# A change to a kernel

A Trainium2 kernel in raw Bass. Each change is traced through the code before it is run; then its result is given, and at the end why.

## The inputs

From the reference program:

~~~python
D_MODEL = 1024
BATCH = 1
SEQ = 1024
DEPTH = 1
D_CONV = D_MODEL
CONV_K = 3
HEAD_DIM = 64
N_HEADS = 16
N_KV_HEADS = 4
GROUP = N_HEADS // N_KV_HEADS
D_ATTN = N_HEADS * HEAD_DIM
D_KV = N_KV_HEADS * HEAD_DIM
WINDOW = 128
BLOCK = 128
ROT_DIM = HEAD_DIM // 4
ROPE_THETA = 500000.0
ATTN_SCALE = 1.0 / math.sqrt(HEAD_DIM)
NEG_INF = -1e30
D_FF = ((8 * D_MODEL // 3 + 255) // 256) * 256
EPS = 1e-5
IN_WIDTHS = (D_CONV, D_CONV, D_CONV, D_ATTN, D_KV, D_KV, D_MODEL, D_MODEL)
N_IN = sum(IN_WIDTHS)
SPLIT_POINTS = tuple(int(v) for v in np.cumsum(IN_WIDTHS)[:-1])
kernel_name = "hybrid_gated_conv_swa_sink_block"
_drawn_inputs = setup_inputs
def setup_inputs(seed: int = 0) -> dict:
    key = jax.random.key(seed)
    ks = jax.random.split(key, 13)
    f32 = jnp.float32
    def w(k, shape, fan_in):
        return jax.random.normal(k, shape, f32) * (fan_in ** -0.5)
    def gain(k, shape):
        return 1.0 + 0.05 * jax.random.normal(k, shape, f32)
    return {
        "x": jax.random.normal(ks[0], (BATCH, SEQ, D_MODEL), f32),
        "g_mix": gain(ks[1], (DEPTH, D_MODEL)),
        "w_in": w(ks[2], (DEPTH, D_MODEL, N_IN), D_MODEL),
        "conv_w": w(ks[3], (DEPTH, CONV_K, D_CONV), CONV_K),
        "attn_sinks": 0.5 * jax.random.normal(ks[4], (DEPTH, N_HEADS), f32),
        "w_conv_out": w(ks[5], (DEPTH, D_CONV, D_MODEL), D_CONV),
        "w_attn_out": w(ks[6], (DEPTH, D_ATTN, D_MODEL), D_ATTN),
        "w_o": w(ks[7], (DEPTH, D_MODEL, D_MODEL), D_MODEL),
        "g_ffn": gain(ks[8], (DEPTH, D_MODEL)),
        "w_gate_up": w(ks[9], (DEPTH, D_MODEL, 2 * D_FF), D_MODEL),
        "w_down": w(ks[10], (DEPTH, D_FF, D_MODEL), D_FF),
        "g_final": gain(ks[11], (D_MODEL,)),
    }
def setup_inputs(seed=0):
    import zlib
    import numpy as np
    out = dict(_drawn_inputs(seed))
    spreads = {}
    factors = {'attn_sinks': 8.0}
    for name, (base, spread) in spreads.items():
        noise = np.random.default_rng([zlib.crc32(name.encode()), seed]).standard_normal(out[name].shape)
        drawn = base * np.exp(spread * noise) if base else spread * noise
        out[name] = __import__('jax').numpy.asarray(drawn.astype(out[name].dtype))
    for name, factor in factors.items():
        out[name] = (out[name] * factor).astype(out[name].dtype)
    return out
~~~

## The kernel

This version passes the check below. Parts that the changes do not touch are left out, as marked.

~~~python
from contextlib import ExitStack, contextmanager
import numpy as np
import concourse.bass as bass
from concourse import mybir
F32 = mybir.dt.float32
F32R = mybir.dt.float32r
U8 = mybir.dt.uint8
ALU = mybir.AluOpType
ACT = mybir.ActivationFunctionType
AX = mybir.AxisListType
P = 128
D = 1024
S = 1024
KT = D // P
HALF = 512
HEAD = 64
N_HEADS = 16
N_KV = 4
GROUP = N_HEADS // N_KV
PAIRS = N_KV // 2
NB = S // P
UNITS = PAIRS * NB
D_FF = ((8 * D // 3 + 255) // 256) * 256
FT = D_FF // P
CHUNKS = (8, 8, 6)
ROT = HEAD // 4
SCALE = float(HEAD) ** -0.5
EPS = 1e-5
NEG = -1e30
T_V = 0
T_K = T_V + PAIRS
T_Q = T_K + PAIRS
T_GATE = T_Q + KT
T_CONV = T_GATE + 2 * KT
T_CO = T_CONV + 3 * KT
T_AO = T_CO + KT
T_WO = T_AO + KT
T_UP = []
T_DOWN = []
# ... lines 40 to 44 left out
TILES = _t
assert sum(CHUNKS) == FT and TILES % 2 == 0
PIECES = ((0, 512), (512, 768), (768, 1024))
RECIP = 256
X_LOADS = ((0, 1), (1, 2), (2, 3), (3, 4), (4, 6), (6, 8))
def x_load_of(k):
    return next(i for i, (a, b) in enumerate(X_LOADS) if a <= k < b)
@contextmanager
def by_two(engine, first, last):
    with engine.Fori(0, (last - first) // 2) as i:
        yield i * 2 + first
def block_kernel(nc, x_t, w_stream, gains, conv_w, sinks, out_t, consts, gate_scratch):
    with ExitStack() as ctx:
        def sb(name, shape, dt=F32):
            return ctx.enter_context(nc.sbuf_tensor(name, shape, dt))
        def sem(name):
            return ctx.enter_context(nc.semaphore(name))
        def psum(name, shape):
            return ctx.enter_context(nc.psum_tensor(name, shape, F32))
        w_raw = [sb(f"w_raw{i}", [P, KT * P]) for i in range(2)]
        w_hi = [sb(f"w_hi{i}", [P, KT * P], F32R) for i in range(2)]
        w_lo = [sb(f"w_lo{i}", [P, KT * P], F32R) for i in range(2)]
        h_at = nc.sbuf_base
        h_hi = sb("h_hi", [P, KT, S], F32R)
        h_lo = sb("h_lo", [P, KT, S], F32R)
# ... lines 70 to 72 left out
        work_a = sb("work_a", [P, S])
        work_b_at = nc.sbuf_base
        work_b = sb("work_b", [P, S + 8])
        work_c_at = nc.sbuf_base
        work_c = sb("work_c", [P, S])
        ident = sb("ident", [P, P])
        mean_w = sb("mean_w", [P, P], F32R)
        keep_cur = sb("keep_cur", [P, P])
        take_cur = sb("take_cur", [P, GROUP * P], U8)
        bias_table = sb("bias_table", [P, 2 * UNITS + 1])
        prev_bias = sb("prev_bias", [P, 1])
        zero = sb("zero", [P, 1])
        gain = sb("gain", [P, 3 * KT])
        taps = sb("taps", [P, 3 * KT])
        sink = sb("sink", [P, 2 * UNITS * GROUP])
        eps = sb("eps", [P, 1])
        row_max = sb("row_max", [P, GROUP])
        top = sb("top", [P, GROUP])
        neg_max = sb("neg_max", [P, GROUP])
        sink_arg = sb("sink_arg", [P, GROUP])
        sink_exp = sb("sink_exp", [P, GROUP])
        exp_sum = sb("exp_sum", [P, GROUP])
        denom = sb("denom", [P, GROUP])
        inv_denom = sb("inv_denom", [P, GROUP])
        with ExitStack() as attention_only:
            def asb(name, shape, dt=F32):
                return attention_only.enter_context(nc.sbuf_tensor(name, shape, dt))
            rope_cos = asb("rope_cos", [P, S])
            rope_sin = asb("rope_sin", [P, S])
            keys = asb("keys", [P, (UNITS + 1) * P])
            values = asb("values", [P, (UNITS + 1) * P])
            with ExitStack() as before_attention:
                v_feature = [before_attention.enter_context(nc.sbuf_tensor(f"v_feature{i}", [P, S], F32))
                             for i in range(PAIRS)]
            q_hi = [asb(f"q_hi{i}", [P, GROUP * P], F32R) for i in range(2)]
            q_lo = [asb(f"q_lo{i}", [P, GROUP * P], F32R) for i in range(2)]
            k_hi = [asb(f"k_hi{i}", [P, 2 * P], F32R) for i in range(2)]
            k_lo = [asb(f"k_lo{i}", [P, 2 * P], F32R) for i in range(2)]
            v_both = [asb(f"v_both{i}", [P, 2, 2, 2, HEAD], F32R) for i in range(2)]
            scores = asb("scores", [P, GROUP, P])
            of_lo = asb("of_lo", [P, GROUP * P])
            prob = asb("prob", [P, GROUP, P])
            pt_cur = asb("pt_cur", [P, GROUP, P])
            pt_prev = asb("pt_prev", [P, GROUP, P])
            pt_hi = [asb(f"pt_hi{i}", [P, GROUP * P], F32R) for i in range(2)]
            pt_lo = [asb(f"pt_lo{i}", [P, GROUP * P], F32R) for i in range(2)]
        c_hi = sb("c_hi", [P, KT, S], F32R)
        c_lo = sb("c_lo", [P, KT, S], F32R)
        ssq_hi = nc.alloc_sbuf_tensor_at("ssq_hi", [P, S], F32R, offset=work_b_at)
        ssq_lo = nc.alloc_sbuf_tensor_at("ssq_lo", [P, S], F32R, offset=work_c_at)
        WD_COLS = CHUNKS[-1] * P
        wd_hi = nc.alloc_sbuf_tensor_at("wd_hi", [P, KT - 2, WD_COLS], F32R, offset=h_at)
        wd_lo = nc.alloc_sbuf_tensor_at("wd_lo", [P, KT - 2, WD_COLS], F32R, offset=h_at + KT * S * 4)
        slot_ps = [psum(f"slot_ps{i}", [P, S]) for i in range(2)]
        scores_ps = psum("scores_ps", [P, S])
        spare_ps = psum("spare_ps", [P, S])
        turn_ps = spare_ps[:, 0:GROUP * P]
        attn_ps = spare_ps[:, GROUP * P:2 * GROUP * P]
        def feature_tile(kt):
            pair, head = kt // GROUP, kt % GROUP
            v = m[:].rearrange("p (a b t q) -> p a b t q", a=PAIRS, b=NB, t=GROUP)
            return v[:, pair, :, head, :]
        def blocks(ap):
            return ap.rearrange("p (b q) -> p b q", b=NB)
        def residual(n):
            return m[:, n * S:(n + 1) * S]
# ... lines 139 to 146 left out
        raw_hi = sem("raw_hi")
        weights_split = sem("weights_split")
# ... lines 149 to 158 left out
        mean_done = sem("mean_done")
        rms_ready = sem("rms_ready")
        rstd_ready = sem("rstd_ready")
        rstd_sq_ready = sem("rstd_sq_ready")
        swapped = sem("swapped")
        cos_part = sem("cos_part")
        sin_part = sem("sin_part")
        roped = sem("roped")
        v_turned = sem("v_turned")
        v_stored = sem("v_stored")
        unit_hi = sem("unit_hi")
        unit_lo = sem("unit_lo")
        scores_done = sem("scores_done")
        mask_ready = sem("mask_ready")
        bias_set = sem("bias_set")
        prev_copied = sem("prev_copied")
        scores_merged = sem("scores_merged")
        max_ready = sem("max_ready")
        top_ready = sem("top_ready")
        shift_ready = sem("shift_ready")
        sink_arg_ready = sem("sink_arg_ready")
        exp_done = sem("exp_done")
        denom_ready = sem("denom_ready")
        inv_ready = sem("inv_ready")
        probs_ready = sem("probs_ready")
# ... lines 184 to 189 left out
        attn_stored = sem("attn_stored")
        gate_tanh = sem("gate_tanh")
        gate_stored = [sem(f"gate_stored{i}") for i in range(2)]
        gate_loaded = [sem(f"gate_loaded{i}") for i in range(2)]
        conv_tap = sem("conv_tap")
        conv_gated = sem("conv_gated")
        branches_added = sem("branches_added")
        x_reloaded = [sem(f"x_reloaded{i}") for i in range(2)]
        silu_tanh = sem("silu_tanh")
        silu_gate = sem("silu_gate")
        ffn_act = sem("ffn_act")
        y_scaled = sem("y_scaled")
        out_dve = sem("out_dve")
        out_pool = sem("out_pool")
        out_stored = sem("out_stored")
        N_CONSTS = len(consts) + 2
        FIRST_PARTS = 4
        FIRST_COLS = KT * P // FIRST_PARTS
        POOL_OUT = 3
        LAST_PIECE = len(PIECES) - 1
        def scaled_by_pool(p, n):
            return p < LAST_PIECE or n >= KT - POOL_OUT
        def pool_scaled_before(p, n):
            return p * KT + (n if p < LAST_PIECE else n - (KT - POOL_OUT))
        def rstd_count(p):
            return 2 + PIECES[p][1] // RECIP
        gate_buf = [work_b, work_c]
        square_buf = [work_a, work_b]
        reload_buf = [work_a, work_b]
        final_ps = slot_ps + [spare_ps]
        def final_square(i, width):
            return work_a[:, i % 2 * HALF:i % 2 * HALF + width]
        block = ctx.enter_context(nc.Block())
        @block.sync
        def _(sp):
            def load_weights(t_expr, slot, count):
                if count is not None:
                    sp.wait_ge(weights_split, count - 2)
                sp.dma_start(w_raw[slot][:], w_stream[bass.ds(t_expr, 1), :, :].rearrange("a p n -> (a p) n")
                             ).then_inc(raw_loaded[slot], 16)
            def load_x(i):
                a, b = X_LOADS[i]
                sp.dma_start(m[:, a * S:b * S].rearrange("p (k s) -> p k s", s=S),
                             x_t[a:b].rearrange("k p s -> p k s")).then_inc(x_loaded[i], 16)
            def load_first_weights(t, cols, done):
                sp.dma_start(w_raw[t][:, cols], w_stream[t][:, cols]).then_inc(done[t], 16)
            sp.dma_start(gain[:], gains).then_inc(gains_loaded, 16)
            load_first_weights(0, slice(0, FIRST_COLS), first_loaded)
            load_x(0)
            load_first_weights(1, slice(0, FIRST_COLS), first_loaded)
            load_x(1)
            load_x(2)
            load_first_weights(0, slice(FIRST_COLS, KT * P), raw_loaded)
            load_first_weights(1, slice(FIRST_COLS, KT * P), raw_loaded)
            for i in range(3, len(X_LOADS)):
                load_x(i)
            for t in (2, 3):
                sp.wait_ge(first_split, 2 * (FIRST_PARTS - 1) + t - 1)
                load_weights(t, t % 2, None)
            for dst, src in ((taps, conv_w), (sink, sinks), (ident, consts["ident"]),
                             (keep_cur, consts["keep_cur"]),
                             (prob[:, 0, :], consts["take_cur"]), (bias_table, consts["bias_table"]),
                             (rope_cos, consts["rope_cos"]), (rope_sin, consts["rope_sin"])):
                sp.dma_start(dst[:], src).then_inc(consts_loaded, 16)
            with by_two(sp, 4, T_GATE + 4) as t:
                for j in range(2):
                    load_weights(t + j, j, t + (j - 1))
            with by_two(sp, T_GATE + 4, T_CONV + 4) as t:
                for j in range(2):
                    load_weights(t + j, j, t + (j - 1))
                    sp.wait_ge(gate_tanh, t + (j - (T_GATE + 3)))
                    sp.dma_start(gate_scratch[bass.ds(t + (j - (T_GATE + 4)), 1), :, :].rearrange("a p n -> (a p) n"),
                                 gate_buf[j][:, 0:S]).then_inc(gate_stored[j], 16)
            with by_two(sp, T_CONV + 4, T_CO + 2) as t:
                for j in range(2):
                    load_weights(t + j, j, t + (j - 1))
            for i in range(2):
                sp.wait_ge(gate_stored[i], 16 * KT)
            sp.wait_ge(conv_gated, KT)
            sp.wait_ge(conv_tap, 3 * KT)
            def reload(j, t, n, source, done):
                sp.wait_ge(psum_read, t - 1)
                sp.dma_start(reload_buf[j][:, 0:S], source[bass.ds(n, 1), :, :].rearrange("a p n -> (a p) n")
                             ).then_inc(done[j], 16)
                load_weights(t + 2, j, t + 1)
            with by_two(sp, 0, 2 * KT) as n:
                for j in range(2):
                    reload(j, n + (T_CO + j), n + j, gate_scratch, gate_loaded)
            with by_two(sp, 0, KT) as n:
                for j in range(2):
                    reload(j, n + (T_WO + j), n + j, x_t, x_reloaded)
            with by_two(sp, T_UP[0] + 2, TILES) as t:
                for j in range(2):
                    load_weights(t + j, j, t + (j - 1))
            for p, (a, b) in enumerate(PIECES):
                for n in range(KT):
                    if scaled_by_pool(p, n):
                        sp.wait_ge(out_pool, pool_scaled_before(p, n) + 1)
                    else:
                        sp.wait_ge(out_dve, n + 1)
                    sp.dma_start(out_t[n][:, a:b], residual(n)[:, a:b]).then_inc(out_stored, 16)
            sp.wait_ge(out_stored, 16 * KT * len(PIECES))
        @block.gpsimd
        def _(pool):
            pool.memset(zero[:], 0.0).then_inc(setup_done, 1)
            pool.memset(mean_w[:].bitcast(F32), 1.0 / D).then_inc(setup_done, 1)
            pool.memset(eps[:], EPS).then_inc(setup_done, 1)
            pool.memset(keys[:, 0:P], 0.0).then_inc(setup_done, 1)
            pool.memset(values[:, 0:P], 0.0).then_inc(setup_done, 1)
            def split(slot, loads, t_plus_1, cols=KT * P):
                pool.wait_ge(raw_loaded[slot], loads)
                pool.wait_ge(tile_done, t_plus_1 - 2)
                hi, lo, raw = w_hi[slot][:, 0:cols], w_lo[slot][:, 0:cols], w_raw[slot][:, 0:cols]
                nc.gpsimd.tensor_tensor(hi, raw, zero[:].to_broadcast([P, cols]), ALU.add).then_inc(raw_hi, 1)
                pool.wait_ge(raw_hi, t_plus_1 - 2)
                nc.gpsimd.tensor_tensor(lo, raw, hi.bitcast(F32), ALU.subtract).then_inc(weights_split, 1)
            pool.wait_ge(setup_done, 1)
            for i in range(FIRST_PARTS):
                for t in range(2):
                    pool.wait_ge((first_loaded if i == 0 else raw_loaded)[t], 16)
                    part = slice(i * FIRST_COLS, (i + 1) * FIRST_COLS)
                    hi, lo, raw = w_hi[t][:, part], w_lo[t][:, part], w_raw[t][:, part]
                    nc.gpsimd.tensor_tensor(hi, raw, zero[:].to_broadcast([P, FIRST_COLS]),
                                            ALU.add).then_inc(first_hi, 1)
                    pool.wait_ge(first_hi, 2 * i + t + 1)
                    nc.gpsimd.tensor_tensor(lo, raw, hi.bitcast(F32), ALU.subtract).then_inc(first_split, 1)
            with pool.Fori(1, T_GATE // 2) as i:
                for j in range(2):
                    split(j, i * 16 + 16, i * 2 + (j + 1))
            def split_unit(n, par):
                v = values[:, bass.ds(n * P, 2 * P)].rearrange("p (x d) -> p x d", d=HEAD)
                v_by_head = [v_both[par][:, :, :, i, :].rearrange("p b h d -> p (b h) d") for i in range(2)]
                for i, (lo, whole, hi) in enumerate((
                        (q_lo[par][:], m[:, bass.ds(n * (GROUP * P), GROUP * P)], q_hi[par][:]),
                        (k_lo[par][:], keys[:, bass.ds(n * P, 2 * P)], k_hi[par][:]),
                        (v_by_head[1], v, v_by_head[0]))):
                    pool.wait_ge(unit_hi, n * 3 + (i + 1))
                    nc.gpsimd.tensor_tensor(lo, whole, hi.bitcast(F32), ALU.subtract).then_inc(unit_lo, 1)
            split_unit(0, 0)
            split(0, 8 * T_GATE + 16, T_GATE + 1)
            with by_two(pool, 0, UNITS - 2) as n:
                for j in range(2):
                    split(1 - j, n * 8 + (8 * T_GATE + 16 * (j + 1)), n + (T_GATE + j + 2))
                    split_unit(n + (j + 1), 1 - j)
            split(1, 8 * (T_CONV - 2) + 16, T_CONV)
            split_unit(UNITS - 1, 1)
            with pool.Fori(T_CONV // 2, T_DOWN[-1] // 2) as i:
                for j in range(2):
                    split(j, i * 16 + 16, i * 2 + (j + 1))
            for j in range(2):
                split(j, 8 * T_DOWN[-1] + 16, T_DOWN[-1] + j + 1, cols=WD_COLS)
            pool.wait_ge(tile_done, T_DOWN[-1])
            for n in range(2, KT):
                t = T_DOWN[-1] + n
                hi, lo, raw = wd_hi[:, n - 2, :], wd_lo[:, n - 2, :], w_raw[t % 2][:, 0:WD_COLS]
                pool.wait_ge(raw_loaded[t % 2], 16 * (t // 2 + 1))
                nc.gpsimd.tensor_tensor(hi, raw, zero[:].to_broadcast([P, WD_COLS]), ALU.add).then_inc(raw_hi, 1)
                pool.wait_ge(raw_hi, t - 1)
                nc.gpsimd.tensor_tensor(lo, raw, hi.bitcast(F32), ALU.subtract).then_inc(weights_split, 1)
            for p, (a, b) in enumerate(PIECES):
                pool.wait_ge(rstd_ready, rstd_count(p))
                for n in range(KT):
                    if scaled_by_pool(p, n):
                        pool.wait_ge(y_scaled, p * KT + n + 1)
                        y = residual(n)[:, a:b]
                        nc.gpsimd.tensor_tensor(y, y, rstd[:, a:b], ALU.mult).then_inc(out_pool, 1)
        @block.tensor
        def _(pe):
            def k_step(ps, slot, rhs, k, start, stop, halves=(0, 1), ready=None):
                for i, (w, r) in enumerate(((w_hi, rhs[0]), (w_lo, rhs[0]), (w_hi, rhs[1]))):
                    if ready is not None and i != 1:
                        pe.wait_ge(ready[i // 2], ready[2] + k + 1)
                    for s in halves:
                        cols = slice(s * HALF, (s + 1) * HALF)
                        last = nc.tensor.matmul(ps[:, cols], w[slot][:, k * P:(k + 1) * P],
                                                r[:, k, cols], start=(start and i == 0),
                                                stop=(stop and i == 2))
                return last
            def product(slot, rhs, k_tiles=KT, halves=(0, 1), ready=None, between=None, ps=None):
                ps = slot_ps[slot] if ps is None else ps
                for k in range(k_tiles):
                    last = k_step(ps, slot, rhs, k, k == 0, k == k_tiles - 1, halves, ready)
                    if between is not None and k in between:
                        between[k]()
                return last
            def slot_free(t_minus_1):
                pe.wait_ge(psum_read, t_minus_1)
            def tile(t, slot, rhs, **how):
                pe.wait_ge(weights_split, t + (-1))
                if "ps" not in how:
                    slot_free(t + (-1))
                product(slot, rhs, **how).then_inc(tile_done, 1)
            def tiles(first, last, rhs, k_tiles=KT, ready=None):
                with by_two(pe, first, last) as t:
                    tile(t, 0, rhs, k_tiles=k_tiles, ready=ready)
                    tile(t + 1, 1, rhs, k_tiles=k_tiles)
            def mean_square(n, pieces=((0, HALF), (HALF, S))):
                pe.wait_ge(ssq_split, 2 * n)
                for a, b in pieces:
                    cols = slice(a, b)
                    nc.tensor.matmul(scores_ps[:, cols], mean_w[:], ssq_hi[:, cols], start=True, stop=False)
                    last = nc.tensor.matmul(scores_ps[:, cols], mean_w[:], ssq_lo[:, cols],
                                            start=False, stop=True)
                last.then_inc(mean_done, 1)
            def turn_values(i):
                pe.wait_ge(psum_read, T_V + i + 1)
                if i:
                    pe.wait_ge(v_stored, i)
                else:
                    pe.wait_ge(psum_read, 4)
                for b in range(NB):
                    last = nc.tensor.transpose(scores_ps[:, b * P:(b + 1) * P],
                                               v_feature[i][:, b * P:(b + 1) * P], ident[:])
                last.then_inc(v_turned, 1)
            H = (h_hi, h_lo)
            C = (c_hi, c_lo)
# ... lines 406 to 413 left out
                    last.then_inc(tile_done, 1)
            tile(2, 0, H, ps=spare_ps, between={4: lambda: mean_square(1)})
            pe.wait_ge(rms_ready, 1)
            tile(3, 1, H, ps=scores_ps)
            tile(4, 0, H)
            pe.wait_ge(consts_loaded, 16 * N_CONSTS)
            tile(5, 1, H, between={0: lambda: turn_values(0), 4: lambda: turn_values(1)})
            tiles(6, T_GATE - 2, H)
            tile(T_GATE - 2, 0, H)
            def score(n, par, h):
                u = n * 2 + h
                if h == 0:
                    pe.wait_ge(unit_hi, n * 3 + 2)
                    pe.wait_ge(unit_lo, n * 3 + 2)
                if not isinstance(u, int) or u > 0:
                    pe.wait_ge(scores_merged, u)
                rows = slice(h * HEAD, (h + 1) * HEAD)
                for t in range(GROUP):
                    dst = scores_ps[:, t * 2 * P:(t + 1) * 2 * P]
                    q_cols = slice(t * P, (t + 1) * P)
                    for i, (q, k) in enumerate(((q_hi, k_hi), (q_lo, k_hi), (q_hi, k_lo))):
                        last = nc.tensor.matmul(dst, q[par][rows, q_cols], k[par][rows, :],
                                                start=(i == 0), stop=(i == 2))
                last.then_inc(scores_done, 1)
            def turn_probs(u):
                pe.wait_ge(probs_ready, u + 1)
                if not isinstance(u, int) or u > 0:
                    pe.wait_ge(pt_masked, u * 2)
                for t in range(GROUP):
                    last = nc.tensor.transpose(turn_ps[:, t * P:(t + 1) * P], prob[:, t, :], ident[:])
                last.then_inc(probs_turned, 1)
            def weigh_values(par, h, u):
                pe.wait_ge(pt_hi_ready, u * 2 + 2)
                pe.wait_ge(pt_lo_ready, u * 2 + 2)
                if not isinstance(u, int) or u > 0:
                    pe.wait_ge(attn_stored, u)
                n = 0
                for pt_of, v_block in ((0, 1), (1, 0)):
                    v = v_both[par][:, v_block, h].rearrange("p a d -> p (a d)")
                    for p in (pt_hi, pt_lo):
                        last = nc.tensor.matmul(attn_ps, v, p[pt_of][:], start=(n == 0), stop=(n == 3))
                        n += 1
                last.then_inc(pv_done, 1)
            def attention_step(n, par, h, first_unit=False):
                u = n * 2 + h
                if not (first_unit and h == 0):
                    score(n, par, h)
                if not first_unit:
                    if h == 0:
                        pe.wait_ge(unit_hi, n * 3)
                        pe.wait_ge(unit_lo, n * 3)
                    weigh_values(1 - par, h, u - 2)
                if not (first_unit and h == 0):
                    turn_probs(u - 1)
                if h == 0:
                    pe.wait_ge(weights_split, n + (T_GATE - 1))
                    slot_free(n + (T_GATE - 1))
                done = product(par, H, halves=(h,))
                if h == 1:
                    done.then_inc(tile_done, 1)
            tile(T_GATE - 1, 1, H, between={3: lambda: score(0, 0, 0)})
            for n in range(2):
                for h in range(2):
                    attention_step(n, n, h, first_unit=(n == 0))
            with by_two(pe, 2, UNITS) as n:
                for par in range(2):
                    for h in range(2):
                        attention_step(n + par, par, h)
            pe.wait_ge(unit_hi, 3 * UNITS)
            pe.wait_ge(unit_lo, 3 * UNITS)
            weigh_values(1, 0, 2 * UNITS - 2)
            turn_probs(2 * UNITS - 1)
            tile(T_CONV, 0, H)
            weigh_values(1, 1, 2 * UNITS - 1)
            tile(T_CONV + 1, 1, H)
            tiles(T_CONV + 2, T_CO, H)
            tiles(T_CO, T_AO, C, ready=(c_hi_ready, c_lo_ready, 0))
            tiles(T_AO, T_WO, H, ready=(h_hi_ready, h_lo_ready, KT))
            tiles(T_WO, T_UP[0], C, ready=(c_hi_ready, c_lo_ready, KT))
            c_base = 2 * KT
            for c, width in enumerate(CHUNKS):
                if c == 0:
                    tile(T_UP[0], 0, H, ready=(h_hi_ready, h_lo_ready, 2 * KT))
                    tile(T_UP[0] + 1, 1, H, between={3: lambda: mean_square(2)})
                    pe.wait_ge(attn_stored, 2 * UNITS)
                    tile(T_UP[0] + 2, 0, H, ps=spare_ps)
                    tile(T_UP[0] + 3, 1, H)
# ... lines 501 to 506 left out
            def down(i, k_tiles):
                (a, b), n = PIECES[i // KT], i % KT
                hi, lo = (w_hi[n], w_lo[n]) if n < 2 else (wd_hi[:, n - 2, :], wd_lo[:, n - 2, :])
                for k in k_tiles:
                    rows = slice(k * P, (k + 1) * P)
                    for j, (w, c) in enumerate(((hi, c_hi), (hi, c_lo), (lo, c_hi))):
                        last = nc.tensor.matmul(final_ps[i % 3][:, a:b], w[:, rows], c[:, k, a:b],
                                                start=(k == 0 and j == 0), stop=(k == width - 1 and j == 2))
                return last
            for i in range(2):
# ... lines 517 to 526 left out
            for i in range(2, KT * len(PIECES)):
# ... lines 528 to 531 left out
                p, n = i // KT, i % KT
                if p > 0 and n == 1:
                    mean_square(2 + p, (PIECES[p - 1],))
            mean_square(3 + LAST_PIECE, (PIECES[-1],))
        @block.scalar
        def _(act):
            def copy(dst, src, done):
                return nc.scalar.activation(dst, src, ACT.Copy).then_inc(done, 1)
            act.wait_ge(setup_done, 5)
            copy(inv_denom[:, 0:1], zero[:], table_loaded)
            act.wait_ge(gains_loaded, 16)
            for k in range(KT):
# ... lines 544 to 546 left out
            def rms(n):
                act.wait_ge(square_added, n * KT)
                copy(ssq_hi[:], rstd_sq[:], ssq_split)
                act.wait_ge(mean_done, n)
                nc.scalar.activation(rstd[:], scores_ps[:], ACT.Sqrt, bias=eps[:]).then_inc(rms_ready, 1)
            for k in range(KT):
                if k >= 2:
                    act.wait_ge(square_added, k - 1)
                nc.scalar.activation(square_buf[k % 2][:, 0:S], residual(k), ACT.Square
                                     ).then_inc(square_ready, 1)
            rms(1)
            for i in range(PAIRS):
                act.wait_ge(v_turned, i + 1)
                copy(values[:, P + i * S:P + (i + 1) * S], scores_ps[:], v_stored)
            def split_qk(n, par):
                copy(q_hi[par][:], m[:, bass.ds(n * (GROUP * P), GROUP * P)], unit_hi)
                copy(k_hi[par][:], keys[:, bass.ds(n * P, 2 * P)], unit_hi)
            def split_v(n, par, first=False):
                if not first:
                    act.wait_ge(pv_done, n * 2 + (-2))
                copy(v_both[par][:, :, :, 0, :].rearrange("p b h d -> p (b h) d"),
                     values[:, bass.ds(n * P, 2 * P)].rearrange("p (x d) -> p x d", d=HEAD), unit_hi)
            act.wait_ge(mask_ready, 1)
            def softmax(u, before_exp=None):
                act.wait_ge(scores_done, u + 1)
                if not isinstance(u, int) or u > 0:
                    act.wait_ge(exp_done, u * (GROUP + 1))
                act.wait_ge(bias_set, u + 1)
                by_head = scores_ps[:].rearrange("p (t w k) -> p t w k", t=GROUP, w=2)
                nc.scalar.activation(scores[:], by_head[:, :, 0, :], ACT.Identity,
                                     bias=prev_bias[:]).then_inc(prev_copied, 1)
                if before_exp is not None:
                    before_exp()
                act.wait_ge(shift_ready, u + 1)
                if not isinstance(u, int) or u > 0:
                    act.wait_ge(probs_turned, u)
                    act.wait_ge(denom_ready, u)
                for t in range(GROUP):
                    nc.scalar.activation(prob[:, t, :], scores[:, t, :], ACT.Exp, bias=neg_max[:, t:t + 1],
                                         scale=SCALE, accum_out=exp_sum[:, t:t + 1]).then_inc(exp_done, 1)
                act.wait_ge(sink_arg_ready, u + 1)
                nc.scalar.activation(sink_exp[:], sink_arg[:], ACT.Exp).then_inc(exp_done, 1)
            def move_lo(u):
                act.wait_ge(pv_done, u + 1)
                if not isinstance(u, int) or u > 0:
                    act.wait_ge(attn_stored, u)
                copy(of_lo[0:HEAD, :], attn_ps[HEAD:2 * HEAD, :], lo_moved)
            def pt_high(u):
                if not isinstance(u, int) or u > 0:
                    act.wait_ge(pv_done, u)
                for i, pt in enumerate((pt_cur, pt_prev)):
                    act.wait_ge(pt_masked, u * 2 + (i + 1))
                    copy(pt_hi[i][:], pt[:].rearrange("p t q -> p (t q)"), pt_hi_ready)
            def gate(n, par, first):
                act.wait_ge(psum_read, n + (T_GATE + 1))
                if not first:
                    act.wait_ge(gate_stored[par], n * 8 + (-8 * par))
                nc.scalar.activation(gate_buf[par][:, 0:S], work_a[:], ACT.Tanh, scale=0.5
                                     ).then_inc(gate_tanh, 1)
            def step(n, par, h, first=False, second=False, last=False):
                u = n * 2 + h
                def for_others():
                    if not (isinstance(n, int) and n == 0):
                        move_lo(u - 2)
                    if h == 0 and not last:
                        split_qk(n + 1, 1 - par)
                    if h == 1 and not last:
                        split_v(n + 1, 1 - par, first=(isinstance(n, int) and n == 0))
                    if h == 1 and not (isinstance(n, int) and n == 0):
                        gate(n - 1, 1 - par, first=second)
                softmax(u, before_exp=for_others)
                if not first:
                    pt_high(u - 1)
            act.wait_ge(roped, PAIRS + GROUP)
            act.wait_ge(v_stored, PAIRS)
            split_qk(0, 0)
            split_v(0, 0, first=True)
            for n in range(4):
                for h in range(2):
                    if (n, h) == (0, 1):
                        act.wait_ge(roped, PAIRS + KT)
                    step(n, n % 2, h, first=(n == 0 and h == 0), second=(n in (1, 2)))
            with by_two(act, 4, UNITS - 2) as n:
                for par in range(2):
                    for h in range(2):
                        step(n + par, par, h)
            for n in (UNITS - 2, UNITS - 1):
                for h in range(2):
                    step(n, n % 2, h, last=(n == UNITS - 1))
            move_lo(2 * UNITS - 2)
            pt_high(2 * UNITS - 1)
            gate(UNITS - 1, 1, first=False)
            move_lo(2 * UNITS - 1)
            with act.Fori(0, KT) as f:
                act.wait_ge(conv_gated, f + 1)
                copy(c_hi[:, bass.ds(f, 1), :].rearrange("p a s -> p (a s)"), work_c[:], c_hi_ready)
            act.wait_ge(tile_done, T_CO)
            act.wait_ge(attn_stored, 2 * UNITS)
            for n in range(KT):
                copy(blocks(h_hi[:, n, :]), feature_tile(n), h_hi_ready)
            with act.Fori(0, KT) as n:
                act.wait_ge(branches_added, n + 1)
                copy(c_hi[:, bass.ds(n, 1), :].rearrange("p a s -> p (a s)"), work_c[:], c_hi_ready)
            for n in range(KT):
                act.wait_ge(psum_read, T_WO + n + 1)
# ... lines 652 to 665 left out
            def final_rms(p):
                a, b = PIECES[p]
                act.wait_ge(mean_done, 3 + p)
                nc.scalar.activation(rstd[:, a:b], scores_ps[:, a:b], ACT.Sqrt, bias=eps[:]
                                     ).then_inc(rms_ready, 1)
# ... lines 671 to 688 left out
        def _(dve):
            V = nc.vector
            def leave_psum(out, in1, t_plus_1, slot, ps=None):
                dve.wait_ge(tile_done, t_plus_1)
                V.tensor_tensor(out, (ps or slot_ps[slot])[:], in1, ALU.mult).then_inc(psum_read, 1)
            def lo_half(out, whole, hi, done):
                return V.tensor_tensor(out, whole, hi.bitcast(F32), ALU.subtract).then_inc(done, 1)
            def add_square(k, n, src):
                dve.wait_ge(square_ready, n * KT + k + 1)
                if k == 0:
                    V.tensor_copy(rstd_sq[:], src).then_inc(square_added, 1)
                else:
                    dve.wait_ge(square_added, n * KT + k)
                    V.tensor_tensor(rstd_sq[:], rstd_sq[:], src, ALU.add).then_inc(square_added, 1)
            def norm(n):
                if n > 1:
                    dve.wait_ge(ssq_split, 2 * n - 1)
                    lo_half(ssq_lo[:], rstd_sq[:], ssq_hi[:], ssq_split)
                dve.wait_ge(rms_ready, n)
                V.reciprocal(rstd[:], rstd[:]).then_inc(rstd_ready, 1)
                dve.wait_ge(rstd_ready, n)
# ... lines 710 to 731 left out
            swap = [i ^ (ROT // 2) if i < ROT else i for i in range(32)]
            def rope(i, t_plus_1, slot, dst, first=False, ps=None):
                leave_psum(work_a[:], rstd[:], t_plus_1, slot, ps)
                if not first:
# ... lines 736 to 744 left out
                if len(dst.shape) == 3:
                    c, b = blocks(c), blocks(b)
                V.tensor_tensor(dst, c, b, ALU.add).then_inc(roped, 1)
            for i in range(PAIRS):
                rope(i, T_K + i + 1, i % 2, keys[:, P + i * S:P + (i + 1) * S], first=(i == 0),
                     ps=(spare_ps, scores_ps)[i])
            def rope_q(i):
                rope(PAIRS + i, T_Q + i + 1, i % 2, feature_tile(i))
# ... lines 753 to 771 left out
            def end_softmax(u):
                dve.wait_ge(exp_done, u * (GROUP + 1) + (GROUP + 1))
                V.tensor_tensor(denom[:], exp_sum[:], sink_exp[:], ALU.add).then_inc(denom_ready, 1)
                dve.wait_ge(denom_ready, u + 1)
                V.reciprocal(inv_denom[:], denom[:]).then_inc(inv_ready, 1)
                dve.wait_ge(inv_ready, u + 1)
                V.tensor_tensor(prob[:], prob[:], inv_denom[:].unsqueeze(2).to_broadcast([P, GROUP, P]),
                                ALU.mult).then_inc(probs_ready, 1)
            def mask_probs(u, first=False):
                dve.wait_ge(probs_turned, u + 1)
                if not first:
                    dve.wait_ge(pt_lo_ready, u * 2)
                by_head = turn_ps.rearrange("p (t q) -> p t q", t=GROUP)
                V.tensor_tensor(pt_cur[:], by_head, keep_cur[:].unsqueeze(1).to_broadcast([P, GROUP, P]),
                                ALU.mult).then_inc(pt_masked, 1)
                dve.wait_ge(pt_masked, u * 2 + 1)
                V.tensor_tensor(pt_prev[:], by_head, pt_cur[:], ALU.subtract).then_inc(pt_masked, 1)
            def pt_low(u):
                for i, pt in enumerate((pt_cur, pt_prev)):
                    dve.wait_ge(pt_hi_ready, u * 2 + (i + 1))
                    lo_half(pt_lo[i][:], pt[:].rearrange("p t q -> p (t q)"), pt_hi[i][:], pt_lo_ready)
            def store_attention(n, h, u):
                rows = slice(h * HEAD, (h + 1) * HEAD)
                dve.wait_ge(pv_done, u + 1)
                dve.wait_ge(lo_moved, u + 1)
                V.tensor_tensor(m[rows, bass.ds(n * (GROUP * P), GROUP * P)], attn_ps[0:HEAD, :],
                                of_lo[0:HEAD, :], ALU.add).then_inc(attn_stored, 1)
            def gate(n, par, first=False):
                if not first:
                    dve.wait_ge(gate_tanh, n)
                leave_psum(work_a[:], rstd[:], n + (T_GATE + 1), par)
            def step(n, par, h, first=0):
                u = n * 2 + h
                begin_softmax(u)
                if first != 1:
                    mask_probs(u - 1, first=(first == 2))
                if not first:
                    store_attention(n - 1, h, u - 2)
                end_softmax(u)
                if first != 1:
                    pt_low(u - 1)
                if h == 0 and first != 1:
                    gate(n - 1, 1 - par, first=(isinstance(n, int) and n == 1))
# ... lines 815 to 832 left out
            padded = work_b
            dve.wait_ge(gate_tanh, UNITS)
            dve.wait_ge(gate_stored[0], 16 * KT)
            dve.wait_ge(gate_stored[1], 16 * KT)
            V.memset(padded[:, 0:2], 0.0).then_inc(setup_done, 1)
            def conv(f, slot):
# ... lines 839 to 928 left out
            def final_rstd(p, a):
                dve.wait_ge(rms_ready, 3 + p)
                V.reciprocal(rstd[:, a:a + RECIP], rstd[:, a:a + RECIP]).then_inc(rstd_ready, 1)
# ... lines 932 to 976 left out
    def cols(w, first, n):
        v = w[:, first:first + n * P].reshape(-1, P, n, P)
        return v.transpose(2, 1, 0, 3)
# ... lines 980 to 997 left out
def kernel(x, g_mix, w_in, conv_w, attn_sinks, w_conv_out, w_attn_out, w_o, g_ffn, w_gate_up,
# ... lines 999 to 1015 left out
    def dram(name, a):
        return nc.dram_tensor(name, a.shape, mybir.dt.from_np(a.dtype), kind="ExternalInput").ap()
    aps = {name: dram(name, a) for name, a in arrays.items()}
    const_aps = {name: dram("const_" + name, a) for name, a in consts.items()}
    out_t = nc.dram_tensor("out_t", (KT, P, S), F32, kind="ExternalOutput").ap()
    scratch = nc.dram_tensor("gate_scratch", (2 * KT, P, S), F32, kind="Internal").ap()
# ... lines 1022 to 1028 left out
~~~

## The check

Each version is built for the chip and then run in the instruction-level simulator with its race detector on. The run must end, and the outputs must be finite and agree with the reference within bounds. A version can fail by a data race, a semaphore race, a deadlock, NaN or inf, wrong values, a read of memory that it has not written, or a refusal by the build. The simulator fills memory that was never written with NaN and refuses most reads of bytes that still belong to an earlier tile.

## Change 1, to the kernel above

~~~diff
--- before.py
+++ after.py
@@ -98,22 +98,25 @@
             def asb(name, shape, dt=F32):
                 return attention_only.enter_context(nc.sbuf_tensor(name, shape, dt))
             rope_cos = asb("rope_cos", [P, S])
+            rope_sin_at = nc.sbuf_base
             rope_sin = asb("rope_sin", [P, S])
             keys = asb("keys", [P, (UNITS + 1) * P])
             values = asb("values", [P, (UNITS + 1) * P])
             with ExitStack() as before_attention:
                 v_feature = [before_attention.enter_context(nc.sbuf_tensor(f"v_feature{i}", [P, S], F32))
                              for i in range(PAIRS)]
-            q_hi = [asb(f"q_hi{i}", [P, GROUP * P], F32R) for i in range(2)]
+            q_hi = asb("q_hi", [P, GROUP * P], F32R)
             q_lo = [asb(f"q_lo{i}", [P, GROUP * P], F32R) for i in range(2)]
-            k_hi = [asb(f"k_hi{i}", [P, 2 * P], F32R) for i in range(2)]
-            k_lo = [asb(f"k_lo{i}", [P, 2 * P], F32R) for i in range(2)]
+            k_hi = asb("k_hi", [P, 2 * P], F32R)
+            k_lo = asb("k_lo", [P, 2 * P], F32R)
+            q_twice = [asb(f"q_twice{i}", [P, 2, GROUP * P], F32R) for i in range(2)]
+            k_both = [asb(f"k_both{i}", [P, 2, 2 * P], F32R) for i in range(2)]
             v_both = [asb(f"v_both{i}", [P, 2, 2, 2, HEAD], F32R) for i in range(2)]
             scores = asb("scores", [P, GROUP, P])
             of_lo = asb("of_lo", [P, GROUP * P])
             prob = asb("prob", [P, GROUP, P])
-            pt_cur = asb("pt_cur", [P, GROUP, P])
-            pt_prev = asb("pt_prev", [P, GROUP, P])
+            pt_cur = nc.alloc_sbuf_tensor_at("pt_cur", [P, GROUP, P], F32, offset=rope_sin_at)
+            pt_prev = nc.alloc_sbuf_tensor_at("pt_prev", [P, GROUP, P], F32, offset=rope_sin_at + GROUP * P * 4)
             pt_hi = [asb(f"pt_hi{i}", [P, GROUP * P], F32R) for i in range(2)]
             pt_lo = [asb(f"pt_lo{i}", [P, GROUP * P], F32R) for i in range(2)]
         c_hi = sb("c_hi", [P, KT, S], F32R)
@@ -168,6 +171,7 @@
         v_stored = sem("v_stored")
         unit_hi = sem("unit_hi")
         unit_lo = sem("unit_lo")
+        unit_placed = sem("unit_placed")
         scores_done = sem("scores_done")
         mask_ready = sem("mask_ready")
         bias_set = sem("bias_set")
@@ -205,6 +209,9 @@
         N_CONSTS = len(consts) + 2
         FIRST_PARTS = 4
         FIRST_COLS = KT * P // FIRST_PARTS
+        PLACE = 8 * 16
+        own_rows = [slice(h * HEAD, (h + 1) * HEAD) for h in range(2)]
+        other_rows = own_rows[::-1]
         POOL_OUT = 3
         LAST_PIECE = len(PIECES) - 1
         def scaled_by_pool(p, n):
@@ -251,15 +258,38 @@
                              (prob[:, 0, :], consts["take_cur"]), (bias_table, consts["bias_table"]),
                              (rope_cos, consts["rope_cos"]), (rope_sin, consts["rope_sin"])):
                 sp.dma_start(dst[:], src).then_inc(consts_loaded, 16)
-            with by_two(sp, 4, T_GATE + 4) as t:
+            def place(n, par, first=False):
+                def move(to, what):
+                    sp.dma_start(to.bitcast(F32), what.bitcast(F32)).then_inc(unit_placed, 16)
+                sp.wait_ge(unit_hi, n * 3 + 2)
+                if not first:
+                    sp.wait_ge(scores_done, n * 2 + (-2))
+                for h, rows in enumerate(own_rows):
+                    for to_rows in own_rows:
+                        move(q_twice[par][to_rows, h, :], q_hi[rows, :])
+                    move(k_both[par][rows, h, :], k_hi[rows, :])
+                sp.wait_ge(unit_lo, n * 3 + 2)
+                for h, rows in enumerate(own_rows):
+                    move(k_both[par][other_rows[h], h, :], k_lo[rows, :])
+            def store_gate(n, par):
+                sp.wait_ge(gate_tanh, n + 1)
+                sp.dma_start(gate_scratch[bass.ds(n, 1), :, :].rearrange("a p n -> (a p) n"),
+                             gate_buf[par][:, 0:S]).then_inc(gate_stored[par], 16)
+            with by_two(sp, 4, T_GATE + 2) as t:
                 for j in range(2):
                     load_weights(t + j, j, t + (j - 1))
-            with by_two(sp, T_GATE + 4, T_CONV + 4) as t:
+            place(0, 0, first=True)
+            for t in range(T_GATE + 2, T_GATE + 4):
+                load_weights(t, t % 2, t - 1)
+            place(1, 1, first=True)
+            with by_two(sp, 1, UNITS - 1) as n:
                 for j in range(2):
-                    load_weights(t + j, j, t + (j - 1))
-                    sp.wait_ge(gate_tanh, t + (j - (T_GATE + 3)))
-                    sp.dma_start(gate_scratch[bass.ds(t + (j - (T_GATE + 4)), 1), :, :].rearrange("a p n -> (a p) n"),
-                                 gate_buf[j][:, 0:S]).then_inc(gate_stored[j], 16)
+                    load_weights(n + (T_GATE + 3 + j), j, n + (T_GATE + 2 + j))
+                    place(n + (j + 1), j)
+                    store_gate(n + (j - 1), j)
+            for n in range(UNITS - 1, UNITS + 1):
+                load_weights(n + T_GATE + 3, (n - 1) % 2, n + T_GATE + 2)
+                store_gate(n - 1, (n - 1) % 2)
             with by_two(sp, T_CONV + 4, T_CO + 2) as t:
                 for j in range(2):
                     load_weights(t + j, j, t + (j - 1))
@@ -320,8 +350,8 @@
                 v = values[:, bass.ds(n * P, 2 * P)].rearrange("p (x d) -> p x d", d=HEAD)
                 v_by_head = [v_both[par][:, :, :, i, :].rearrange("p b h d -> p (b h) d") for i in range(2)]
                 for i, (lo, whole, hi) in enumerate((
-                        (q_lo[par][:], m[:, bass.ds(n * (GROUP * P), GROUP * P)], q_hi[par][:]),
-                        (k_lo[par][:], keys[:, bass.ds(n * P, 2 * P)], k_hi[par][:]),
+                        (q_lo[par][:], m[:, bass.ds(n * (GROUP * P), GROUP * P)], q_hi[:]),
+                        (k_lo[:], keys[:, bass.ds(n * P, 2 * P)], k_hi[:]),
                         (v_by_head[1], v, v_by_head[0]))):
                     pool.wait_ge(unit_hi, n * 3 + (i + 1))
                     nc.gpsimd.tensor_tensor(lo, whole, hi.bitcast(F32), ALU.subtract).then_inc(unit_lo, 1)
@@ -423,17 +453,18 @@
             def score(n, par, h):
                 u = n * 2 + h
                 if h == 0:
-                    pe.wait_ge(unit_hi, n * 3 + 2)
-                    pe.wait_ge(unit_lo, n * 3 + 2)
+                    pe.wait_ge(unit_lo, n * 3 + 1)
+                    pe.wait_ge(unit_placed, n * PLACE + PLACE)
                 if not isinstance(u, int) or u > 0:
                     pe.wait_ge(scores_merged, u)
-                rows = slice(h * HEAD, (h + 1) * HEAD)
+                rows = own_rows[h]
                 for t in range(GROUP):
                     dst = scores_ps[:, t * 2 * P:(t + 1) * 2 * P]
                     q_cols = slice(t * P, (t + 1) * P)
-                    for i, (q, k) in enumerate(((q_hi, k_hi), (q_lo, k_hi), (q_hi, k_lo))):
-                        last = nc.tensor.matmul(dst, q[par][rows, q_cols], k[par][rows, :],
-                                                start=(i == 0), stop=(i == 2))
+                    nc.tensor.matmul(dst, q_twice[par][:, h, q_cols], k_both[par][:, h, :],
+                                     start=True, stop=False)
+                    last = nc.tensor.matmul(dst, q_lo[par][rows, q_cols], k_both[par][rows, h, :],
+                                            start=False, stop=True)
                 last.then_inc(scores_done, 1)
             def turn_probs(u):
                 pe.wait_ge(probs_ready, u + 1)
@@ -558,9 +589,11 @@
             for i in range(PAIRS):
                 act.wait_ge(v_turned, i + 1)
                 copy(values[:, P + i * S:P + (i + 1) * S], scores_ps[:], v_stored)
-            def split_qk(n, par):
-                copy(q_hi[par][:], m[:, bass.ds(n * (GROUP * P), GROUP * P)], unit_hi)
-                copy(k_hi[par][:], keys[:, bass.ds(n * P, 2 * P)], unit_hi)
+            def split_qk(n, first=False):
+                if not first:
+                    act.wait_ge(unit_placed, n * PLACE)
+                copy(q_hi[:], m[:, bass.ds(n * (GROUP * P), GROUP * P)], unit_hi)
+                copy(k_hi[:], keys[:, bass.ds(n * P, 2 * P)], unit_hi)
             def split_v(n, par, first=False):
                 if not first:
                     act.wait_ge(pv_done, n * 2 + (-2))
@@ -609,7 +642,7 @@
                     if not (isinstance(n, int) and n == 0):
                         move_lo(u - 2)
                     if h == 0 and not last:
-                        split_qk(n + 1, 1 - par)
+                        split_qk(n + 1)
                     if h == 1 and not last:
                         split_v(n + 1, 1 - par, first=(isinstance(n, int) and n == 0))
                     if h == 1 and not (isinstance(n, int) and n == 0):
@@ -619,7 +652,7 @@
                     pt_high(u - 1)
             act.wait_ge(roped, PAIRS + GROUP)
             act.wait_ge(v_stored, PAIRS)
-            split_qk(0, 0)
+            split_qk(0, first=True)
             split_v(0, 0, first=True)
             for n in range(4):
                 for h in range(2):
~~~

### Trace

1. Diff in order.
- Allocation: `q_hi`, `k_hi`, `k_lo` become single; `q_twice` and `k_both` (two slots each) are new; `pt_cur` and `pt_prev` move onto `rope_sin` at `rope_sin_at`.
- Names: semaphore `unit_placed`, `PLACE = 128`, `own_rows`, `other_rows`.
- SP: `place` (8 DMAs), `store_gate`, regrouped weight loads.
- Pool: `split_unit` uses single `q_hi`, `k_hi`, `k_lo`.
- PE: `score` waits on `unit_lo` 3n+1 and `unit_placed`; two matmuls per head instead of three, into the same `scores_ps` columns.
- ACT: `split_qk(n)` waits `unit_placed, n * PLACE`, except the first.

2. Space. UNITS = 16. `rope_cos` 4096, `rope_sin` 4096, `keys` 17*128*4 = 8704 and `values` 8704 give 25600. Then `q_hi` 2048, `q_lo` 4096, `k_hi` 1024, `k_lo` 1024, `q_twice` 8192, `k_both` 4096, `v_both` 4096, `scores`, `of_lo` and `prob` 6144, `pt_hi` 4096, `pt_lo` 4096: 38912. The total is 64512. The attention stack is closed before `c_hi` and `c_lo`, which take 65536 from the same base. The peak is therefore still set by `c_hi`/`c_lo` and does not grow.

3. Does a new address alias live data? `v_feature` covers 25600 to 33792. `q_hi`, `q_lo`, `k_hi` and `k_lo` now cover exactly that range, and `q_twice` starts at 33792. PE reads `v_feature` in `turn_values`; ACT writes `q_hi` only after `act.wait_ge(v_stored, PAIRS)`, which follows `v_turned`. Pool's `q_lo` and `k_lo` wait on `unit_hi`, later still. Ordered.

4. `pt_cur` + `pt_prev` = 2*2048 = 4096, exactly `rope_sin`. Could `mask_probs(0)` overwrite `rope_sin` before the last q tile is roped? ACT runs `act.wait_ge(roped, PAIRS + KT)` before step (0,1), and `prev_copied` for u=1 comes after it. The body of `begin_softmax` and the DVE order around `rope_q` are partly left out. DVE is strict FIFO per the Trainium skill's PSUM page, and `psum_read` counts require the q tiles before the gate tiles. The printed lines show no write ahead of that last read, and the left-out order cannot be guessed at.

5. Late overlap: `c_hi[:,1]` lands on `pt_cur`. ACT writes it after `conv_gated` 2; DVE's `pt_low(31)`, which waits for ACT's own `pt_high(31)` through `pt_hi_ready`, belongs to attention, before conv. `c_lo[:,0]` covers `k_lo` and the start of `q_twice`. Their last readers are `place(15)` and `score(14)`; PE waits for all of `unit_placed` 2048 before `score(15)`, and the conv tiles follow on PE. `pt_hi` and `pt_lo`, at 56320 to 64512, lie in `c_lo[:,5]` and up, long after `weigh_values(1, 1, 31)`, which precedes tile T_CONV+1. Closed as far as conv is printed.

6. Count in `place`: per h two q moves and one k_hi move, so 6, plus two k_lo moves: 8 DMAs of 16 = 128 = `PLACE`. Can place(n+1) fill the count of place(n), the trap the DMA page of the Trainium skill describes for a shared semaphore? place(n+1) waits `unit_hi` 3n+5, which ACT reaches only after `act.wait_ge(unit_placed, n * PLACE)` with argument n+1, meaning place(n) has entirely landed. Only full multiples are awaited. No mixing.

7. Reads in `place(n)`. `unit_hi` rises q, k, v per unit, so 3n+2 covers `q_hi` and `k_hi`; `unit_lo` 3n+2 covers `k_lo`. For n=0: 2 and 2; n=7: 23 and 23; n=15: 47 and 47. All sources are written.

8. Overwrites of singles. `q_hi(n+1)` waits `unit_placed` (n+1)*128, which covers place(n)'s reads; place(n) itself waited `unit_lo` 3n+2, so Pool's reads of `q_hi` and `k_hi` are done too. Pool writes `k_lo(n+1)` after `unit_hi` 3n+5, itself after place(n). Ordered.

9. Overwrites of doubles. `place(n)` waits `scores_done` 2n-2. Scores of unit n-2 end at u = 2n-3, count 2n-2: exact. n=2 waits 2; n=15 waits 28. `q_lo[par]` for n is written after `unit_hi` 3n+1, which ACT gives inside step(n-1, 0), after `scores_done` 2n-1. Unit n-2 is finished.

10. Arithmetic of `score`. `q_twice[:, h]` holds q_hi of head half h in both halves; `k_both[own rows, h]` is k_hi and the other rows are k_lo. The K=128 product gives q_hi·k_hi + q_hi·k_lo; the second adds q_lo·k_hi from `k_both[par][rows, h, :]`. The same three terms as before. `start=True` on the first, none on the second, groups in sequence: the bank clear at t=1 comes after t=0's group is complete. Operands start at matching partitions 0 or 64. MATMULs start and complete in program order, says the Trainium skill's PSUM page; the full-array matmul shares rows with the 64-row one, so these are not disjoint row tiles.

11. DMA legality. Both sides are bitcast to F32, so there is no cast on the SP queue; each side's partition step is dim 0 only. 64 rows by 2048 bytes is far from the 65,535-descriptor limit.

12. SP loads: T_GATE = 12, T_CONV = 28. Loads 4..13; place(0); 14, 15; place(1). Loop n=1,3,...,13: n=1 loads 16 (slot 0), place(2,0), gate 0; then 17, place(3,1), gate 1. n=7: 22, place(8,0), gate 6. n=13: 28, place(14,0), gate 12; 29, place(15,1), gate 13. Tail: 30 with gate 14, 31 with gate 15. Next is T_CONV+4 = 32. Nothing missed; slots match parity.

13. Does SP block something it waits for? place(0) needs splits only through tile 11, already loaded, and `roped` 6. PE tile 11 waits for place(0) inside `between`, and Pool's `split_unit(0, 0)` needs `tile_done` 10 only. place(1) needs `unit_lo` 5: Pool splits tile 13, which needs `tile_done` 12, meaning tile 11, whose score needs place(0) only. No cycle.

14. Steady state: load n+15 needs tile n+13 split, which needs PE's unit n-1; place(n+1) needs ACT step(n, 0); store_gate(n-1) needs ACT step(n, 1), hence score(n) only. PE needs place(n+1) later, in unit n+1. At n=14 and 15 the same holds. ACT gate(2) waits store 0, issued before place(3). Progress on every trip.

15. Dropped PE wait `unit_hi` 3n+2: `unit_placed` implies it. `weigh_values` keeps its own `unit_hi`/`unit_lo` waits for v.

16. No fault is established. The riskiest access is the reuse of `rope_sin` by `pt_cur`, supported by `act.wait_ge(roped, PAIRS + KT)` and DVE order; the riskiest handshake, the single `q_hi`, is closed by `act.wait_ge(unit_placed, n * PLACE)`. The forecast is a pass, with the remaining doubt in left-out DVE lines.

Verdict before the run: it passes the check (chance of passing: 84 in 100).

### Result

The version passed the check.

## Why change 1 passed

A near version failed with a data race:

~~~text
RaceCondition: Serialization hazard (Pool instruction with Q7 core 4 reading SBUF partitions 64-79 then Pool instruction with Q7 core 0 reading SBUF partitions 64-79): the earlier instruction is Pool instruction #46 and engine Pool is only synchronized with Pool instructions through #45 when the current instruction issues; two Q7 cores both reading, or both writing, the same 16 SBUF partitions at the same time can corrupt data and hang the Pool engine (seen on trn2 hardware). Make the Pool engine wait for the earlier instruction's completion before it issues the current one.
Earlier instruction:
[cut]
~~~

From that version to this one (the hunks that bear on the fault; 10 others are left out):

~~~diff
--- before.py
+++ after.py
@@ -255,13 +259,36 @@
                              (rope_cos, consts["rope_cos"]), (rope_sin, consts["rope_sin"])):
                 sp.dma_start(dst[:], src).then_inc(consts_loaded, 16)
-            with by_two(sp, 4, T_GATE + 4) as t:
+            def place(n, par, first=False):
+                def move(to, what):
+                    sp.dma_start(to.bitcast(F32), what.bitcast(F32)).then_inc(unit_placed, 16)
+                sp.wait_ge(unit_hi, n * 3 + 2)
+                if not first:
+                    sp.wait_ge(scores_done, n * 2 + (-2))
+                for h, rows in enumerate(own_rows):
+                    for to_rows in own_rows:
+                        move(q_twice[par][to_rows, h, :], q_hi[rows, :])
+                    move(k_both[par][rows, h, :], k_hi[rows, :])
+                sp.wait_ge(unit_lo, n * 3 + 2)
+                for h, rows in enumerate(own_rows):
+                    move(k_both[par][other_rows[h], h, :], k_lo[rows, :])
+            def store_gate(n, par):
+                sp.wait_ge(gate_tanh, n + 1)
+                sp.dma_start(gate_scratch[bass.ds(n, 1), :, :].rearrange("a p n -> (a p) n"),
+                             gate_buf[par][:, 0:S]).then_inc(gate_stored[par], 16)
+            with by_two(sp, 4, T_GATE + 2) as t:
                 for j in range(2):
                     load_weights(t + j, j, t + (j - 1))
-            with by_two(sp, T_GATE + 4, T_CONV + 4) as t:
+            place(0, 0, first=True)
+            for t in range(T_GATE + 2, T_GATE + 4):
+                load_weights(t, t % 2, t - 1)
+            place(1, 1, first=True)
+            with by_two(sp, 1, UNITS - 1) as n:
                 for j in range(2):
-                    load_weights(t + j, j, t + (j - 1))
-                    sp.wait_ge(gate_tanh, t + (j - (T_GATE + 3)))
-                    sp.dma_start(gate_scratch[bass.ds(t + (j - (T_GATE + 4)), 1), :, :].rearrange("a p n -> (a p) n"),
-                                 gate_buf[j][:, 0:S]).then_inc(gate_stored[j], 16)
+                    load_weights(n + (T_GATE + 3 + j), j, n + (T_GATE + 2 + j))
+                    place(n + (j + 1), j)
+                    store_gate(n + (j - 1), j)
+            for n in range(UNITS - 1, UNITS + 1):
+                load_weights(n + T_GATE + 3, (n - 1) % 2, n + T_GATE + 2)
+                store_gate(n - 1, (n - 1) % 2)
             with by_two(sp, T_CONV + 4, T_CO + 2) as t:
                 for j in range(2):
@@ -321,16 +348,12 @@
                     split(j, i * 16 + 16, i * 2 + (j + 1))
             def split_unit(n, par):
-                q = m[:, bass.ds(n * (GROUP * P), GROUP * P)]
-                k = keys[:, bass.ds(n * P, 2 * P)]
                 v = values[:, bass.ds(n * P, 2 * P)].rearrange("p (x d) -> p x d", d=HEAD)
                 v_by_head = [v_both[par][:, :, :, i, :].rearrange("p b h d -> p (b h) d") for i in range(2)]
-                def lo_half(lo, whole, hi, hi_steps):
-                    pool.wait_ge(unit_hi, n * UNIT_HI + hi_steps)
+                for i, (lo, whole, hi) in enumerate((
+                        (q_lo[par][:], m[:, bass.ds(n * (GROUP * P), GROUP * P)], q_hi[:]),
+                        (k_lo[:], keys[:, bass.ds(n * P, 2 * P)], k_hi[:]),
+                        (v_by_head[1], v, v_by_head[0]))):
+                    pool.wait_ge(unit_hi, n * 3 + (i + 1))
                     nc.gpsimd.tensor_tensor(lo, whole, hi.bitcast(F32), ALU.subtract).then_inc(unit_lo, 1)
-                for h, rows in enumerate(own_rows):
-                    lo_half(q_lo[par][rows, :], q[rows, :], q_twice[par][rows, h, :], h + 1)
-                for h, rows in enumerate(own_rows):
-                    lo_half(k_both[par][other_rows[h], h, :], k[rows, :], k_both[par][rows, h, :], h + 5)
-                lo_half(v_by_head[1], v, v_by_head[0], UNIT_HI)
             split_unit(0, 0)
             split(0, 8 * T_GATE + 16, T_GATE + 1)
~~~

The easiest break is in Pool's `split_unit`. The new score layout wants head halves on chosen partitions, and a half-height Pool instruction starting at partition 64 changes which Q7 core touches which rows.

The near version did this: `lo_half(q_lo[par][rows, :], q[rows, :], q_twice[par][rows, h, :], h + 1)`, and the same kind of call for `k_both`. With cores counted from the operand's start, its h=1 call gives partitions 64-79 to core 0, while a full-height instruction gives them to core 4. Its message names exactly these two readers, with Pool synchronised only through the instruction before #46. The later reader is an h=1 call, the only kind of printed Pool call that reads from partition 64; the earlier is an unwaited full-height instruction, likely a subtract, since the h=0 call spans only 64 partitions and has no core-4 share. Those calls wait on `unit_hi`, a count that ACT raises in the printed version, which does not say Pool has finished. The hazard rule is from the message.

Here `(q_lo[par][:], m[:, bass.ds(n * (GROUP * P), GROUP * P)], q_hi[:])` and `(k_lo[:], keys[:, bass.ds(n * P, 2 * P)], k_hi[:])` start at 0 and span 128 partitions, so each core keeps its rows. SP's `place` moves the halves instead, guarded by `act.wait_ge(unit_placed, n * PLACE)`.

The trace in hindsight. The forecast was right. Steps 6 to 9 decided it: 8 × 16 = 128 per unit, with every reuse of the single buffers waited for. The trace did not examine Pool's partition starts, the risk that broke the near version; the full-height operands close it.

Step 14, "hence score(n) only", is false: in `step(n, 1)` ACT also waits `pv_done` 2n (through `move_lo` and `split_v`), `attn_stored` 2n-1 and `psum_read` n+12 before `gate_tanh`. Those counts belong to unit n-1's work, though PE issues the last of it, `weigh_values` for u = 2n-1, in its own unit n right after `score(n, par, 1)`; none of it needs `store_gate(n-1)`, so its progress conclusion stands.

Step 4 rested on left-out `begin_softmax` and DVE lines. The pass settles the `rope_sin` reuse and the handshakes for the simulated check, not for a chip; a chip run is not run.

To carry over. When a change makes Pool instructions work on partial partition ranges beside full-height ones, count the Q7 cores from each operand's start and require a wait on Pool's own earlier completion wherever two cores meet on the same 16 partitions.
